# A change to a kernel

A Trainium2 kernel in Tile. Each change is traced through the code before it is run; then its result is given, and at the end why.

## The inputs

From the reference program:

~~~python
D_MODEL = 1024
BATCH = 1
SEQ = 512
DEPTH = 1
D_MIX = D_MODEL
HEAD_SIZE = 64
RWKV_DIM = D_MIX // 2
RWKV_HEADS = RWKV_DIM // HEAD_SIZE
POOL_DIM = D_MIX - RWKV_DIM
POOL_WINDOWS = (2, 4, 8, 16)
POOL_GROUPS = len(POOL_WINDOWS)
POOL_GROUP_DIM = POOL_DIM // POOL_GROUPS
DECAY_LORA = max(32, int(round(1.8 * D_MODEL ** 0.5 / 32)) * 32)
AAA_LORA = max(32, int(round(1.8 * D_MODEL ** 0.5 / 32)) * 32)
GATE_LORA = max(32, int(round(0.6 * D_MODEL ** 0.8 / 32)) * 32)
N_DIR = 2
RWKV_IN = 3 * RWKV_DIM + N_DIR * DECAY_LORA + N_DIR * AAA_LORA + GATE_LORA
D_IN = RWKV_IN + POOL_DIM
RWKV_SPLITS = (RWKV_DIM, 2 * RWKV_DIM, 3 * RWKV_DIM,
               3 * RWKV_DIM + N_DIR * DECAY_LORA,
               3 * RWKV_DIM + N_DIR * DECAY_LORA + N_DIR * AAA_LORA)
GN_EPS = 64e-5
RMS_EPS = 1e-5
N_KEYS = 128
N_EXPERTS = N_KEYS * N_KEYS
PEER_HEADS = 8
PEER_TOPK = 16
PEER_QDIM = 256
PEER_KHALF = PEER_QDIM // 2
PEER_BLOCK = 128
DEPTH_2 = 2
CHUNK = 64
def setup_inputs(seed=0):
    out = dict(first_inputs(seed))
    for name, value in second_inputs(seed + 1).items():
        if name != "x":
            out[name + "_2"] = value
    return out
def setup_inputs(seed=0):
    import zlib
    import numpy as np
    out = dict(_drawn_inputs(seed))
    spreads = {}
    factors = {'mem_norm_2': 8.0,
     'gla_gate_b_2': 3.506,
     'gla_out_norm_2': 13.565,
     'mem_qk_norm_2': 8.0,
     'conv_b_2': 2.848}
    for name, (base, spread) in spreads.items():
        noise = np.random.default_rng([zlib.crc32(name.encode()), seed]).standard_normal(out[name].shape)
        drawn = base * np.exp(spread * noise) if base else spread * noise
        out[name] = __import__('jax').numpy.asarray(drawn.astype(out[name].dtype))
    for name, factor in factors.items():
        out[name] = (out[name] * factor).astype(out[name].dtype)
    return out
~~~

## The kernel

This version passes the check below. Parts that the changes do not touch are left out, as marked.

~~~python
from contextlib import ExitStack
import math
import numpy as np
import concourse.bass as bass
import concourse.tile as tile
from concourse import mybir
F32 = mybir.dt.float32
F32R = mybir.dt.float32r
BF16 = mybir.dt.bfloat16
U32 = mybir.dt.uint32
AF = mybir.ActivationFunctionType
ALU = mybir.AluOpType
AX = mybir.AxisListType
PSUM = bass.MemoryType.PSUM
D = 1024
S = 512
NT = 4
KD = D // 128
# ... lines 19 to 22 left out
    return np.concatenate(out, axis=1)
# ... lines 24 to 29 left out
        self.parts, self.at, self.n = [], {}, 0
# ... lines 31 to 36 left out
        self.at[name] = self.n
        self.n += c
    def array(self):
        return np.concatenate(self.parts, axis=1)
def layout1(i):
# ... lines 42 to 75 left out
    lv = np.zeros((64, 2, 64), f)
# ... lines 77 to 91 left out
    at, n, parts = {}, 0, []
    for k, v in c.items():
        at[k] = (n, v.shape[1])
# ... lines 95 to 100 left out
def mm3(nc, out, l, r, start, stop):
    nc.tensor.matmul(out=out, lhsT=l[0], rhs=r[0], start=start, stop=False)
    nc.tensor.matmul(out=out, lhsT=l[0], rhs=r[1], start=False, stop=False)
    nc.tensor.matmul(out=out, lhsT=l[1], rhs=r[0], start=False, stop=stop)
# ... lines 105 to 108 left out
    V = nc.vector
# ... lines 110 to 112 left out
    V.reciprocal(out=r, in_=r)
    V.tensor_tensor(out=t, in0=m, in1=r, op=ALU.mult)
    V.scalar_tensor_tensor(out=t, in0=t, scalar=-0.5, in1=r, op0=ALU.mult, op1=ALU.mult)
    V.scalar_tensor_tensor(out=t, in0=t, scalar=1.5, in1=r, op0=ALU.add, op1=ALU.mult)
# ... lines 117 to 126 left out
def transpose_split(g, xn, hT, tb, ps, tag):
    nc = g.nc
    for h in range(2):
        pt = ps.tile([128, 4, 128], F32, tag=tag, name="ptr")
# ... lines 131 to 133 left out
def norm_hT(g, w_row, eps, hT, ps, tag, src=None, side="left", tiles=range(4)):
    nc, tc = g.nc, g.tc
    rt = dict(side=side, reuse_waits="tile")
    with tc.tile_pool(name="nrmw", bufs=1, **rt) as pw, tc.tile_pool(name="nrm", bufs=2, **rt) as p, \
            tc.tile_pool(name="nrms", bufs=4, **rt) as small:
        wbc = pw.tile([128, D], F32, name="wbc")
        nc.sync.dma_start(out=wbc, in_=w_row.partition_broadcast(128))
        for tb in tiles:
# ... lines 142 to 171 left out
def mixer(g, I):
    nc, tc = g.nc, g.tc
    V, A, G = nc.vector, nc.scalar, nc.gpsimd
    es = ExitStack()
    with es:
# ... lines 177 to 181 left out
        at, ca = g.at["pv1"], g.at["cst1"]
# ... lines 183 to 191 left out
        V.tensor_tensor(out=c0, in0=pvt[:, at["mu0"]:at["mu0"] + 16], in1=pvt[:, at["mu1"]:at["mu1"] + 16], op=ALU.add)
        V.tensor_scalar(out=c0, in0=c0, scalar1=-1.0, scalar2=1.0, op0=ALU.mult, op1=ALU.add)
        w.oka = kp.tile([128, 4], F32, name="oka")
        V.tensor_scalar(out=w.oka, in0=pvt[:, at["k_a"]:at["k_a"] + 4], scalar1=-1.0, scalar2=1.0, op0=ALU.mult, op1=ALU.add)
# ... lines 196 to 202 left out
        w.ps = es.enter_context(tc.tile_pool(name="w_ps", bufs=2, space=PSUM))
        w.pi = es.enter_context(tc.tile_pool(name="w_pi", bufs=2, space=PSUM))
        w.pr = es.enter_context(tc.tile_pool(name="w_pr", bufs=1, space=PSUM))
        mid = es.enter_context(ExitStack())
        with ExitStack() as tmp, tc.tile_pool(name="m_h", bufs=1, side="right") as hp, tc.tile_pool(name="m_w", bufs=WINB, side="right") as wp, \
                tc.tile_pool(name="m_ps", bufs=3, space=PSUM) as pm:
# ... lines 209 to 222 left out
            with tc.tile_pool(name="m_t", bufs=1, side="right") as tp:
# ... lines 224 to 230 left out
                for b in ORDER:
# ... lines 232 to 244 left out
                    if b < 16:
# ... lines 246 to 275 left out
                        if 10 <= b < 14:
# ... lines 277 to 280 left out
                            for d, src in ((0, dst), (1, vr)):
                                pt = w.pr.tile([128, 4, 128], F32, tag="r", name="ptr")
# ... lines 283 to 336 left out
        rt = dict(side="right", reuse_waits="tile")
# ... lines 338 to 345 left out
        w.pc = es.enter_context(tc.tile_pool(name="w_pc", bufs=1, space=PSUM, reuse_waits="tile"))
# ... lines 347 to 373 left out
        for tb in range(NT):
            acc[0, tb] = (w.ps, w.pi)[tb // 2].tile([128, S], F32, tag="pi"[tb // 2], name="acc")
        out_terms(0, early, True, False)
        for tb in range(3):
# ... lines 378 to 384 left out
        for tb in range(NT):
# ... lines 386 to 392 left out
        for tb in range(NT):
            nc.sync.dma_start(out=g.x[:, tb], in_=I["x"][tb * 128:(tb + 1) * 128, :])
            for half in range(2):
                xs = g.x[:, tb, half * 512:(half + 1) * 512]
# ... lines 397 to 409 left out
RAWB, WINB = 2, 3
def wkv_keys(g, w, h, kt, kk):
    nc = g.nc
    V, A = nc.vector, nc.scalar
# ... lines 414 to 416 left out
        V.tensor_scalar(out=kk[:, jj], in0=kt[:, jj], scalar1=w.col("k_k", j), scalar2=None, op0=ALU.mult)
        sq = w.e.tile([128, S], F32, tag="u2", name="sq")
        A.activation(out=sq, in_=kk[:, jj], func=AF.Square)
        p = w.ps.tile([128, S], F32, tag="p", name="p")
        nc.tensor.matmul(out=p, lhsT=w.bo, rhs=sq, start=True, stop=True)
        V.tensor_scalar(out=m[:, jj], in0=p, scalar1=1e-24, scalar2=None, op0=ALU.max)
# ... lines 423 to 425 left out
    V.tensor_tensor(out=kk, in0=kk, in1=r, op=ALU.mult)
    for jj in range(2):
        nc.sync.dma_start(out=g.rkk[2 * h + jj, :, 2], in_=kk[:, jj])
def wkv_set(g, w, j, pool, apool, bpool):
    P = Ctx()
# ... lines 431 to 437 left out
def wkv_load(g, w, j, pool, apool):
    P = wkv_set(g, w, j, pool, apool, w.b)
# ... lines 440 to 443 left out
def wkv_terms(g, w, j, spill=None):
    nc = g.nc
    V, A, G = nc.vector, nc.scalar, nc.gpsimd
    tp, ps, col = w.e, w.ps, w.col
    P = None if spill is not None else wkv_set(g, w, j, w.p, w.a, tp)
# ... lines 449 to 461 left out
    A.activation(out=y0, in_=sg, func=AF.Exp, scale=-CE)
    u = tp.tile([128, 2, S], F32, tag="u", name="u")
    A.activation(out=u, in_=y0, func=AF.Ln)
    W = tp.tile([128, 2, S], F32, tag="W", name="W")
    for d in range(2):
        V.scalar_tensor_tensor(out=u[:, d], in0=sg[:, d], scalar=CE, in1=u[:, d], op0=ALU.mult, op1=ALU.add)
        V.scalar_tensor_tensor(out=sg[:, d], in0=u[:, d], scalar=1.0, in1=y0[:, d], op0=ALU.subtract, op1=ALU.mult, reverse0=True)
        G.tensor_copy(out=w.w1[:, d, ::64], in_=sg[:, d, ::64])
        G.memset(sg[:, d, ::64], 0.0)
        V.tensor_tensor_scan(out=W[:, d], data0=sg[:, d], data1=w.w1[:, d], initial=0.0, op0=ALU.mult, op1=ALU.add)
    A.activation(out=u, in_=W, func=AF.Ln)
    A.activation(out=u, in_=u, func=AF.Exp, scale=-1.0)
    kd, bT = sg, a
    for d in range(2):
        A.activation(out=kd[:, d], in_=a[:, d], func=AF.Identity, scale=col("k_a", j), bias=w.oka[:, j:j + 1])
        G.tensor_tensor(out=kd[:, d], in0=k[d], in1=kd[:, d], op=ALU.mult)
        G.tensor_tensor(out=bT[:, d], in0=kk[d], in1=a[:, d], op=ALU.mult)
    for d in range(2):
        V.tensor_tensor(out=y0[:, d], in0=W[:, d], in1=u[:, d], op=ALU.mult)
        V.scalar_tensor_tensor(out=y0[:, d], in0=y0[:, d], scalar=2.0, in1=u[:, d], op0=ALU.subtract, op1=ALU.mult, reverse0=True)
    G.tensor_copy(out=w.WC[j], in_=W[:, :, 63::64])
# ... lines 483 to 486 left out
        V.scalar_tensor_tensor(out=AR[:, :, 1:64], in0=k3[:, :, 1:], scalar=-1.0, in1=W3[:, :, 0:63], op0=ALU.mult, op1=ALU.mult)
        V.tensor_scalar(out=AR[:, :, 0], in0=k3[:, :, 0], scalar1=-1.0, scalar2=None, op0=ALU.mult)
# ... lines 489 to 492 left out
        (G if d else V).tensor_tensor(out=AR[:, :, 64:128], in0=chunks(r[d]), in1=W3, op=ALU.mult)
# ... lines 494 to 497 left out
    G.tensor_tensor(out=s, in0=kd[:, 0], in1=kd[:, 1, ::-1], op=ALU.add)
    V.scalar_tensor_tensor(out=s, in0=r[0], scalar=col("r_k", j), in1=s, op0=ALU.mult, op1=ALU.mult)
    p = ps.tile([128, S], F32, tag="p", name="p")
    nc.tensor.matmul(out=p, lhsT=w.bo, rhs=s, start=True, stop=True)
    A.activation(out=s, in_=p, func=AF.Copy)
# ... lines 503 to 506 left out
    V, A = nc.vector, nc.scalar
# ... lines 508 to 521 left out
def wkv_inverse(g, w, P):
    nc = g.nc
    V, A, G = nc.vector, nc.scalar, nc.gpsimd
    ps, ip, mp = w.pi, w.i, w.m
# ... lines 526 to 533 left out
    X = ip.tile([128, 16, 16], F32, tag="X", name="X")
# ... lines 535 to 540 left out
        V.tensor_tensor(out=pr[:, 0:t, 0:t], in0=X[:, 0:t, t:t + 1].rearrange("p s o -> p o s").to_broadcast([128, t, t]),
                        in1=Tb[:, 0:t, 0:t].rearrange("p s c -> p c s"), op=ALU.mult)
        V.tensor_reduce(out=Tb[:, t, 0:t], in_=pr[:, 0:t, 0:t], axis=AX.X, op=ALU.add)
    Tt = ip.tile([128, 16, 16], F32, tag="Tt", name="Tt")
    G.tensor_copy(out=Tt, in_=Tb.rearrange("p s t -> p t s"))
# ... lines 546 to 558 left out
    for lv in range(2):
# ... lines 560 to 575 left out
def wkv_chain(g, w, P):
    nc = g.nc
    V, A, G = nc.vector, nc.scalar, nc.gpsimd
    pc, j = w.pc, P.j
    E = [slice(0, 64), slice(64, 128)]
    P.oT = w.g.tile([128, S], F32, tag="oT", name="oT", bufs=2)
    po = Z = None
# ... lines 583 to 586 left out
    for i in range(8):
        if i % 4 == 0:
            Z = w.z.tile([128, 4, 2, 2, 64], F32, tag="Z", name="Z")
# ... lines 590 to 597 left out
            po = pc.tile([128, 2, 4, 64], F32, tag="o", name="o")
# ... lines 599 to 608 left out
        for e, q in enumerate(E):
            for d in range(2):
                nc.tensor.matmul(out=po[q, d, i % 4], lhsT=z[q, e, d], rhs=P.AR[d][q, i, 64:128], start=(i % 4 == 0 and d == 0), stop=False)
# ... lines 612 to 630 left out
        for e, q in enumerate(E):
            for d in range(2):
                nc.tensor.matmul(out=po[q, d, i % 4], lhsT=z[:, e, d], rhs=P.sc[:, d, i, e, 64:128],
                                 start=False, stop=(i % 4 == 3 and d == 1))
        if i == 3:
            A.activation(out=P.oT[:, 0:256], in_=po[:, 0], func=AF.Copy)
            A.activation(out=P.oT[:, :255:-1].rearrange("p (c t) -> p c t", c=4), in_=po[:, 1], func=AF.Copy)
        elif i == 7:
            f = P.oT[:, 256:512].rearrange("p (c t) -> p c t", c=4)
            b = P.oT[:, 255::-1].rearrange("p (c t) -> p c t", c=4)
            V.tensor_tensor(out=f, in0=po[:, 0], in1=f, op=ALU.add)
            V.tensor_tensor(out=b, in0=po[:, 1], in1=b, op=ALU.add)
def wkv_out(g, w, P):
    nc = g.nc
    V, A, G = nc.vector, nc.scalar, nc.gpsimd
    ps, tp, j, o = w.pr, w.g, P.j, P.oT
# ... lines 647 to 652 left out
    G.tensor_tensor(out=bn, in0=bn, in1=vt, op=ALU.mult)
    p = ps.tile([128, S], F32, tag="r", name="p")
    nc.tensor.matmul(out=p, lhsT=w.bo, rhs=o, start=True, stop=True)
    V.scalar_tensor_tensor(out=o, in0=p, scalar=-1.0 / 64, in1=o, op0=ALU.mult, op1=ALU.add)
    m = tp.tile([128, S], F32, tag="m", name="m")
    A.activation(out=m, in_=o, func=AF.Square)
    p = ps.tile([128, S], F32, tag="r", name="p")
    nc.tensor.matmul(out=p, lhsT=w.bo, rhs=m, start=True, stop=True)
    V.tensor_scalar(out=m, in0=p, scalar1=1.0 / 64, scalar2=64e-5, op0=ALU.mult, op1=ALU.add)
# ... lines 662 to 664 left out
    V.tensor_tensor(out=r, in0=o, in1=r, op=ALU.mult)
    A.activation(out=r, in_=r, func=AF.Identity, scale=w.col("lnw", j), bias=w.col("lnb", j))
    V.tensor_tensor(out=r, in0=r, in1=bn, op=ALU.add)
    V.tensor_tensor(out=r, in0=r, in1=gt, op=ALU.mult)
# ... lines 669 to 679 left out
def layout2(i):
# ... lines 681 to 694 left out
    at, n, parts = {}, 0, []
    for k, v in c.items():
        at[k] = (n, v.shape[1])
        n += v.shape[1]
        parts.append(v)
    o["cst2"] = np.concatenate(parts, axis=1)
    return o, {"cst2": at}
def topk16(V, vals, idx, src, tmp):
    V.max(out=vals[:, 0:8], in_=src)
    V.max_index(out=idx[:, 0:8], in_max=vals[:, 0:8], in_values=src)
    V.match_replace(out=tmp, in_to_replace=vals[:, 0:8], in_values=src, imm_value=-3.0e38)
    V.max(out=vals[:, 8:16], in_=tmp)
    V.max_index(out=idx[:, 8:16], in_max=vals[:, 8:16], in_values=tmp)
def peer(g, I):
    nc, tc = g.nc, g.tc
    V, A, G = nc.vector, nc.scalar, nc.gpsimd
    es = ExitStack()
    with es:
        hp = es.enter_context(tc.tile_pool(name="p_h", bufs=1))
# ... lines 714 to 725 left out
        G.iota(iota, pattern=[[1, 128]], base=0, channel_multiplier=0, allow_small_or_imprecise_dtypes=True)
        with tc.tile_pool(name="p_q", bufs=1) as qp:
            vals = qp.tile([128, NT, 16, 16], F32, name="vals")
            idx = qp.tile([128, NT, 16, 16], U32, name="idx")
            with tc.tile_pool(name="p_n", bufs=2) as np_, tc.tile_pool(name="p_n1", bufs=1) as n1, \
                    tc.tile_pool(name="p_ns", bufs=4) as small, \
                    tc.tile_pool(name="p_w", bufs=3) as wp, tc.tile_pool(name="p_ps", bufs=2, space=PSUM) as ps:
                wbc = n1.tile([128, D], F32, name="wbc")
                nc.sync.dma_start(out=wbc, in_=I["nw"][1:2, :].partition_broadcast(128))
                keys = n1.tile([128, 16, 128], F32, name="keys")
                nc.sync.dma_start(out=keys, in_=I["keys_l"].rearrange("p (a b) -> p a b", a=16))
                for tb in range(NT):
                    xn = h3 if tb == 3 else np_.tile([128, D], F32, tag="xn", name="xn")
                    norm_rows(g, g.x[:, tb], wbc, 1e-5, xn, small)
                    transpose_split(g, xn, hT, tb, ps, "tr")
                for b in range(16):
                    hi, lo = load_split(g, wp, I["wq_l"][:, b * 1024:(b + 1) * 1024], [128, 1024], "wq", G)
                    p = ps.tile([128, S], F32, tag="mm", name="pmm")
                    for k in range(KD):
                        mm3(nc, p, (hi[:, k * 128:(k + 1) * 128], lo[:, k * 128:(k + 1) * 128]), (hT[0][:, k], hT[1][:, k]),
# ... lines 746 to 748 left out
                    p = ps.tile([128, NT, 128], F32, tag="sc", name="psc")
                    for tb in range(NT):
                        nc.tensor.matmul(out=p[:, tb], lhsT=q[:, tb * 128:(tb + 1) * 128], rhs=keys[:, b], start=True, stop=True)
                    s = np_.tile([128, NT, 128], F32, tag="s", name="s")
                    A.activation(out=s, in_=p, func=AF.Copy)
                    for tb in range(NT):
                        tmp = np_.tile([128, 128], F32, tag="tmp", name="tmp")
                        topk16(V, vals[:, tb, b], idx[:, tb, b], s[:, tb], tmp)
            gp = es.enter_context(tc.tile_pool(name="p_g", bufs=EARLY, side="right"))
            gls = {}
            def first(j):
                hi, lo = load_split(g, up, I["u_l"][j], [128, 1024], "u", G if j < EARLY else V)
                p = sp_.tile([128, TD], F32, tag="S", name="S")
                for k in range(KD):
                    mm3(nc, p, (hi[:, k * 128:(k + 1) * 128], lo[:, k * 128:(k + 1) * 128]), (hT[0][:, k, 0:TD], hT[1][:, k, 0:TD]),
# ... lines 764 to 779 left out
            with tc.tile_pool(name="p_t", bufs=2) as tp, tc.tile_pool(name="p_t1", bufs=1) as t1, \
                    tc.tile_pool(name="p_tp", bufs=2, space=PSUM) as ps, tc.tile_pool(name="p_ta", bufs=1, space=PSUM) as pa:
# ... lines 782 to 790 left out
                for tb in range(NT):
# ... lines 792 to 807 left out
                    V.tensor_tensor(out=ga, in0=sc, in1=sc[:, :, 0:1].to_broadcast([128, 8, 16]), op=ALU.subtract)
                    A.activation(out=ga, in_=ga, func=AF.Exp)
                    sm = tp.tile([128, 8], F32, tag="sm", name="sm")
                    V.tensor_reduce(out=sm, in_=ga, axis=AX.X, op=ALU.add)
                    V.reciprocal(out=sm, in_=sm)
                    V.tensor_tensor(out=ga, in0=ga, in1=sm[:, :, None].to_broadcast([128, 8, 16]), op=ALU.mult)
# ... lines 814 to 818 left out
                    p = ps.tile([128, 4, 128], F32, tag="pb", name="t4")
# ... lines 820 to 822 left out
                    ts = slice(tb * 128, (tb + 1) * 128)
# ... lines 824 to 838 left out
                V.tensor_tensor(out=ab[:, 1], in0=posT, in1=pro, op=ALU.subtract)
                for s_, (src, dst) in enumerate(((i1T, i1s), (i2T, i2s))):
                    acc = pa.tile([128, S], F32, tag=f"acc{s_}", name=f"acc{s_}")
                    mks = []
                    for q in range(18):
                        if q < 16:
                            pb = ps.tile([128, S], F32, tag="pb", name="pb")
# ... lines 846 to 855 left out
                p = ps.tile([128, 4, 128], F32, tag="pb", name="t4")
                nc.tensor.transpose(out=p[:, 0], in_=cf, identity=g.ident)
                V.tensor_copy(out=code3, in_=p[:, 0])
        with tc.tile_pool(name="p_r", bufs=3) as rp, tc.tile_pool(name="p_st", bufs=2) as stp, \
                tc.tile_pool(name="p_rp", bufs=3, space=PSUM) as ps:
            for c in range(TD // WCH):
                st = stp.tile([128, 128, WCH], F32, tag="st", name="st")
                for t0 in range(0, WCH, 4):
                    L = rp.tile([128, 4, 128], F32, tag="L", name="L")
                    R = rp.tile([128, 4, 128], F32, tag="R", name="R")
                    p = ps.tile([128, 4, 128], F32, tag="w", name="w")
# ... lines 867 to 885 left out
        one = es.enter_context(tc.tile_pool(name="p_one", bufs=1))
# ... lines 887 to 891 left out
        def gather(n):
            s = n % 128
            r = rows.tile([128, D], F32, tag="r", name="r")
            G.indirect_dma_start(out=r, out_offset=None, in_=I["u_r" if n < 128 else "v_r"],
                                 in_offset=bass.IndirectOffsetOnAxis(ap=code3[:, s:s + 1], axis=0))
            if n < 128:
                V.scalar_tensor_tensor(out=junk, in0=r, scalar=1.0, in1=h3, op0=ALU.mult, op1=ALU.mult,
                                       accum_out=dots[:, s:s + 1])
# ... lines 900 to 912 left out
        with tc.manual_schedule(engines={mybir.EngineType.Pool}):
            for j in range(128):
                gs = list(range(gathered(j), gathered(j + 1)))
                for n in gs[:1]:
# ... lines 917 to 924 left out
                G.tensor_tensor(out=vl[:, 0:at_], in0=vraw[:, 0:at_], in1=vh[:, 0:at_].bitcast(F32), op=ALU.subtract)
                if at_ < 1024:
                    V.tensor_tensor(out=vl[:, at_:], in0=vraw[:, at_:], in1=vh[:, at_:].bitcast(F32), op=ALU.subtract)
                for n in gs[1:]:
# ... lines 929 to 940 left out
                if 128 - LAST <= j < 127:
                    continue
                for tb in range(NTD):
                    ts = slice(tb * 128, (tb + 1) * 128)
                    for q, (ah, al, vh, vl) in enumerate(held):
                        for h in range(2):
                            hs = slice(h * 512, (h + 1) * 512)
                            mm3(nc, acc[tb][h], (ah[:, ts], al[:, ts]), (vh[:, hs], vl[:, hs]), j == 0,
# ... lines 949 to 953 left out
        with tc.tile_pool(name="p_fs", bufs=4) as small:
            wbc = rows.tile([128, D], F32, tag="r", name="wbc")
            nc.sync.dma_start(out=wbc, in_=I["nw"][2:3, :].partition_broadcast(128))
            for tb in (3, 0, 1, 2):
                src = out3
                if tb < 3:
                    src = rows.tile([128, D], F32, tag="r", name="src")
                    for h in range(2):
                        hs = slice(h * 512, (h + 1) * 512)
                        V.tensor_tensor(out=src[:, hs], in0=acc[tb][h], in1=g.x[:, tb, hs], op=ALU.add)
                norm_rows(g, src, wbc, 1e-5, g.x[:, tb], small)
NFF = 22
# ... lines 966 to 968 left out
def _rows(w, blocks):
    return np.concatenate([_cols(np.concatenate([w[:, a:a + m] for a, m in bl], axis=1), [(0, sum(m for _, m in bl))])
                           for bl in blocks], axis=1)
def layout3(i):
    f = np.float32
    o, at = {}, {}
# ... lines 975 to 978 left out
    o["lamv"] = i["diff_lambda_2"][0].reshape(1, 256)
# ... lines 980 to 988 left out
    for q in range(2):
        pk.add(f"dqk{q}", np.tile(i["diff_qk_norm_2"][0, q], 2))
        for l in range(2):
            pk.add(f"mqk{l}{q}", np.tile(i["mem_qk_norm_2"][l, q], 2))
    pk.add("don", i["diff_out_norm_2"][0])
# ... lines 994 to 1009 left out
    return o, at
def setup3(g, I):
    nc = g.nc
    nv = I["pv3"].shape[1]
# ... lines 1014 to 1019 stand in the diff
    nc.gpsimd.tensor_scalar(out=rs, in0=rs, scalar1=1.0 / w, scalar2=eps, op0=ALU.mult, op1=ALU.add)
    nc.gpsimd.tensor_tensor(out=rs, in0=rs, in1=g.negh[:, 0:1].to_broadcast([128, n]), op=ALU.pow)
def load_w(g, wp, src, n, pool):
    nc = g.nc
    raw = wp.tile([128, n], F32, tag="raw", name="raw", bufs=3)
    nc.sync.dma_start(out=raw, in_=src)
    hi = wp.tile([128, n], F32R, tag="wh", name="wh")
    lo = wp.tile([128, n], F32R, tag="wl", name="wl")
    split(nc, hi, lo, raw, nc.gpsimd if pool else None)
    return hi, lo
def project(g, wT, hT, width, wp, ps, evac, tiles=range(4)):
    nc = g.nc
    ws = [load_w(g, wp, wT[:, k * width:(k + 1) * width], width, k % 2) for k in range(KD)]
    for tb in tiles:
        p = ps.tile([128, width], F32, tag="pj", name="pj")
        t = slice(tb * 128, (tb + 1) * 128)
        for k in range(KD):
            mm3(nc, p, (hT[0][:, k, t], hT[1][:, k, t]), ws[k], k == 0, k == KD - 1)
        evac(tb, p)
# ... lines 1039 to 1045 stand in the diff
    for mt in range(2):
        xt = p.tile([128, D], F32, tag="xin", name="xin", bufs=1)
        nc.sync.dma_start(out=xt, in_=I["mem"][mt * 128:(mt + 1) * 128, :])
        xn = p.tile([128, D], F32, tag="xn", name="xn", bufs=1)
        norm_rows(g, xt, wbc, EPS2, xn, small)
        transpose_split(g, xn, mT, mt, pool["pw"], "pw")
    q = [pool[n].tile([128, 512], F32, tag=n, name=f"pkv{mt}") for mt, n in enumerate(("po", "oT"))]
    for k in range(KD):
        w = load_split(g, p, I[f"w_kv{l}"][k * 128:(k + 1) * 128, :], [128, 512], "wk", G if k % 2 else None)
        for mt in range(2):
            t = slice(mt * 128, (mt + 1) * 128)
            mm3(nc, q[mt], (mT[0][:, k, t], mT[1][:, k, t]), w, k == 0, k == KD - 1)
    for mt in range(2):
        t = slice(mt * 128, (mt + 1) * 128)
        A.activation(out=vm[:, mt], in_=q[mt][:, 256:512], func=AF.Copy)
        sq = p.tile([128, 256], F32, tag="sqm", name="sqm")
        A.activation(out=sq, in_=q[mt][:, 0:256], func=AF.Square)
        rs = small.tile([128, 4], F32, tag="rs4", name="rs4")
        head_rstd(g, small, rs, heads(sq), 4, 64, EPS2)
        V.tensor_tensor(out=heads(sq), in0=heads(q[mt][:, 0:256]), in1=rs[:, :, None].to_broadcast([128, 4, 64]), op=ALU.mult)
# ... lines 1066 to 1074 stand in the diff
    nc = g.nc
    V, A, G = nc.vector, nc.scalar, nc.gpsimd
    sq = tp.tile([128, 256], F32, tag="msq", name="msq")
    A.activation(out=sq, in_=v, func=AF.Square)
    rs = small.tile([128, 4], F32, tag="rs4", name="rs4")
    head_rstd(g, small, rs, heads(sq), 4, 64, EPS2)
    V.tensor_tensor(out=heads(sq), in0=heads(v), in1=rs[:, :, None].to_broadcast([128, 4, 64]), op=ALU.mult)
    pt = ps.tile([128, 2, 128], F32, tag="pt", name="pt")
    for j in range(2):
        nc.tensor.transpose(out=pt[:, j], in_=sq[:, j * 128:(j + 1) * 128], identity=g.ident)
    A.activation(out=mqT[:, :, tb * 128:(tb + 1) * 128], in_=pt, func=AF.Copy, scale=gs)
def cross(g, l, qT, kz, vm, yT, tp, small, pool):
    nc = g.nc
    V, A, G = nc.vector, nc.scalar, nc.gpsimd
    for j in range(2):
# ... lines 1090 to 1104 stand in the diff
            pt = pool["pw"].tile([128, 2, 2, 128], F32, tag="pw", name="ptt")
            for e in range(2):
                for mt in range(2):
                    nc.tensor.transpose(out=pt[:, e, mt], in_=pe[:, e, mt * 128:(mt + 1) * 128], identity=g.ident)
            for e in range(2):
                A.activation(out=PT[e][:, :, t], in_=pt[:, e], func=AF.Copy)
        po = pool["oT"].tile([128, S], F32, tag="oT", name="pom")
        for e in range(2):
            for mt in range(2):
# ... lines 1114 to 1136 stand in the diff
    g.tiles = range(4) if l else (3, 0, 1, 2)
# ... lines 1138 to 1152 stand in the diff
            with tc.tile_pool(name="l_m", bufs=2, reuse_waits="tile") as p:
                memory_kv(g, I, l, kz, vm, p, small, pool)
            yp = pool_("l_y", 1)
            last = (3, 4, 5) if l else (4, 5)
            return {k: tuple(hT[q][:, k] for q in range(2)) if k in last else
                    tuple(yp.tile([128, S], F32R, name=f"y{k}{q}") for q in range(2)) for k in range(8)}
        (gla if l else diff)(g, I, l, es, hT, mem, kz, vm, mqT, gs, wp, tp, small, pool)
    conv_ffn(g, I, l)
# ... lines 1161 to 1189 stand in the diff
                qk = tp.tile([128, 256], F32, tag="qk", name="qk")
                A.activation(out=qk, in_=p[:, 0:256], func=AF.Copy)
                A.activation(out=vN[:, tb, h], in_=p[:, 256:384], func=AF.Copy)
                sq = tp.tile([128, 256], F32, tag="sq", name="sq")
                A.activation(out=sq, in_=qk, func=AF.Square)
                rs = small.tile([128, 4], F32, tag="rsq", name="rsq")
                head_rstd(g, small, rs, heads(sq), 4, 64, EPS2)
                V.tensor_tensor(out=heads(sq), in0=heads(qk), in1=rs[:, :, None].to_broadcast([128, 4, 64]), op=ALU.mult)
# ... lines 1198 to 1207 stand in the diff
            oT = pool["oT"].tile([128, S], F32, tag="oT", name="oT")
            for tb in range(NT):
                t = slice(tb * 128, (tb + 1) * 128)
                n = (tb + 1) * 128
                ex = tp.tile([128, 2, 512], F32, tag="big", name="ex")
# ... lines 1213 to 1227 stand in the diff
                p = pool["pw"].tile([128, 4, 128], F32, tag="pw", name="pw")
                for u in range(tb + 1):
                    nc.tensor.transpose(out=p[:, u], in_=w[:, u * 128:(u + 1) * 128], identity=g.ident)
                wT = tp.tile([128, 4, 128], F32, tag="wT", name="wT")
                A.activation(out=wT[:, 0:tb + 1], in_=p[:, 0:tb + 1], func=AF.Copy)
                po = pool["po"].tile([128, 128], F32, tag="po", name="po")
                for u in range(tb + 1):
                    nc.tensor.matmul(out=po, lhsT=wT[:, u], rhs=vN[:, u, h], start=(u == 0), stop=(u == tb))
                o = tp.tile([128, 128], F32, tag="o", name="o")
                s1 = small.tile([128, 1], F32, tag="s1", name="s1")
                A.activation(out=o, in_=po, func=AF.Square, accum_out=s1)
                G.tensor_scalar(out=s1, in0=s1, scalar1=1.0 / 128, scalar2=EPS2, op0=ALU.mult, op1=ALU.add)
                G.tensor_tensor(out=s1, in0=s1, in1=g.negh[:, 0:1], op=ALU.pow)
# ... lines 1241 to 1247 stand in the diff
            A.activation(out=v, in_=p, func=AF.Copy)
            mem_queries(g, l, tb, v, mqT, tp, small, pool["pt"], gs)
        project(g, I["w_d_l"][:, 0:KD * 256], hT, 256, wp, pool["pj"], mq, g.tiles)
        proj(0)
        yT = mem()
# ... lines 1253 to 1258 left out
        for h in range(6):
            bs = tp.tile([128, 640], F32, tag="bs", name="bs", bufs=1)
            lh = tab[:, h:h + 1].to_broadcast([32, 128])
            for a, n in ((0, 512), (512, 128)):
                p = pool["lg"].tile([128, 512], F32, tag="lg", name="pb")
# ... lines 1264 to 1269 left out
        cross(g, l, mqT, kz, vm, yT, tp, small, pool)
# ... lines 1271 to 1274 left out
        out_part(g, yT, I[f"w_out{l}"], [0, 1, 2, 3, 6, 7], wp, pool["pj"])
        out_part(g, yT, I[f"w_out{l}"], [4, 5], wp, pool["pj"])
def gla(g, I, l, es, hT, mem, kz, vm, mqT, gs_, wp, tp, small, pool):
    nc, tc = g.nc, g.tc
    V, A, G = nc.vector, nc.scalar, nc.gpsimd
    if True:
# ... lines 1281 to 1289 left out
        nc.sync.dma_start(out=gon, in_=I["gon"].partition_broadcast(128).rearrange("p o d -> p (o d)"))
        glT = ap.tile([16, S], F32, name="glT")
        gs = ap.tile([128, NT, 4, 192], F32, name="gs")
        def mq(tb, p):
            v = tp.tile([128, 272], F32, tag="mv", name="mv")
            A.activation(out=v, in_=p, func=AF.Copy)
            pt = pool["pt"].tile([16, 128], F32, tag="pt", name="ptg")
            nc.tensor.transpose(out=pt, in_=v[:, 0:16], identity=g.ident)
            A.activation(out=glT[:, tb * 128:(tb + 1) * 128], in_=pt, func=AF.Copy)
            mem_queries(g, l, tb, v[:, 16:272], mqT, tp, small, pool["pt"], gs_)
        def gates():
            es_ = []
            for h in range(4):
                px = pool["lg"].tile([96, S], F32, tag="lg", name="px")
# ... lines 1304 to 1306 left out
                A.activation(out=cs[h], in_=px, func=AF.Identity, bias=g.c3(f"gb{h}")[0:96])
                A.activation(out=e, in_=cs[h], func=AF.Abs)
            for e in es_:
                A.activation(out=e, in_=e, func=AF.Exp, scale=-1.0)
            for e in es_:
                A.activation(out=e, in_=e, func=AF.Ln, bias=1.0)
            for h in range(4):
                e, x = es_[h], cs[h]
                V.scalar_tensor_tensor(out=e, in0=x, scalar=0.0, in1=e, op0=ALU.min, op1=ALU.subtract)
                V.tensor_tensor_scan(out=x, data0=rs_[0:96], data1=e, initial=0.0, op0=ALU.mult, op1=ALU.add)
            for h in range(4):
                A.activation(out=dec[h], in_=chunks(cs[h])[:, :, 63:64].rearrange("p c o -> p (c o)"), func=AF.Exp, scale=1.0 / 16)
        def rproj(q):
            def evac(tb, p):
                o = gs[:, tb, 2 * q:2 * q + 2]
# ... lines 1322 to 1324 left out
            project(g, I["w_g_l"][:, o:o + KD * 384], hT, 384, wp, pool["pj"], evac, g.tiles)
        def proj(h):
            def evac(tb, p):
# ... lines 1328 to 1330 left out
                pt = pool["pt"].tile([96, 2, 128], F32, tag="pt", name="ptq")
                for q in range(2):
                    nc.tensor.transpose(out=pt[:, q], in_=t[:, 96 * q:96 * q + 96], identity=g.ident)
                for q in range(2):
                    A.activation(out=qk[h % 2][q][:, tb * 128:(tb + 1) * 128], in_=pt[:, q], func=AF.Copy, scale=(1.0 if q else 96 ** -0.5))
            o = KD * (272 + 768 + 384 * h)
            project(g, I["w_g_l"][:, o:o + KD * 384], hT, 384, wp, pool["pj"], evac, g.tiles)
        def attend(h):
# ... lines 1339 to 1344 left out
            A.activation(out=qe, in_=cs[h], func=AF.Exp, scale=1.0 / 16)
            A.activation(out=ki, in_=cs[h], func=AF.Exp, scale=-1.0 / 16)
            c3 = chunks(cs[h])
            V.tensor_tensor(out=chunks(kt), in0=c3[:, :, 63:64].to_broadcast([96, 8, 64]), in1=c3, op=ALU.subtract)
            A.activation(out=kt, in_=kt, func=AF.Exp, scale=1.0 / 16)
# ... lines 1350 to 1355 left out
            pf = pool["lg"].tile([128, 4, 128], F32, tag="lg", name="pf")
            for tb in range(NT):
                t = slice(tb * 128, (tb + 1) * 128)
                nc.tensor.matmul(out=pf[:, tb], lhsT=ke[:, t], rhs=qi[:, t], start=True, stop=True)
            for e_ in range(2):
                r = slice(64 * e_, 64 * e_ + 64)
                A.activation(out=sc[r, :, r], in_=pf[r, :, r], func=AF.Copy)
            pp = pool["lg"].tile([128, 4, 128], F32, tag="lg", name="pp")
            for tb in range(NT):
                t = slice(tb * 128, (tb + 1) * 128)
                nc.tensor.matmul(out=pp[:, tb], lhsT=ki[:, t], rhs=qe[:, t], start=True, stop=True)
            V.copy_predicated(out=sc, mask=pm, data=pp)
            kn = tp.tile([128, NT, 96], F32, tag="kn", name="kn")
            p = pool["pw"].tile([128, NT, 96], F32, tag="pw", name="pk")
            for tb in range(NT):
# ... lines 1371 to 1373 left out
            for tb in range(NT):
                v = vN[:, tb, h]
                po = pool["po"].tile([128, 192], F32, tag="po", name="po")
                for e_ in range(2):
                    r = slice(64 * e_, 64 * e_ + 64)
                    c = 2 * tb + e_
                    nc.tensor.matmul(out=po[r], lhsT=qe[:, c * 64:(c + 1) * 64], rhs=st, start=True, stop=False)
# ... lines 1381 to 1386 left out
                nc.tensor.matmul(out=po, lhsT=sc[:, tb], rhs=v, start=False, stop=True)
                s1 = small.tile([128, 1], F32, tag="s1", name="s1")
                jk = tp.tile([128, 192], F32, tag="jk", name="jk", bufs=1)
                A.activation(out=jk, in_=po, func=AF.Square, accum_out=s1)
                G.tensor_scalar(out=s1, in0=s1, scalar1=1.0 / 192, scalar2=EPS2, op0=ALU.mult, op1=ALU.add)
                G.tensor_tensor(out=s1, in0=s1, in1=g.negh[:, 0:1], op=ALU.pow)
                V.scalar_tensor_tensor(out=gs[:, tb, h], in0=po, scalar=s1, in1=gs[:, tb, h], op0=ALU.mult, op1=ALU.mult)
        def outT(j):
            for u in range(3):
                p = pool["oT"].tile([128, S], F32, tag="oT", name="oT")
                for tb in range(NT):
                    fl = gs[:, tb].rearrange("p h d -> p (h d)")
                    c = (3 * j + u) * 128
                    nc.tensor.transpose(out=p[:, tb * 128:(tb + 1) * 128], in_=fl[:, c:c + 128], identity=g.ident)
                split(nc, yT[3 * j + u][0], yT[3 * j + u][1], p)
        project(g, I["w_g_l"][:, 0:KD * 272], hT, 272, wp, pool["pj"], mq, g.tiles)
        rproj(0)
        rproj(1)
        yT = mem()
        ap = es.enter_context(tc.tile_pool(name="g_b", bufs=1, reuse_waits="tile"))
        vN = ap.tile([128, NT, 4, 192], F32, name="vN")
# ... lines 1408 to 1418 left out
        cross(g, l, mqT, kz, vm, yT, tp, small, pool)
# ... lines 1420 to 1427 left out
        out_part(g, yT, I[f"w_out{l}"], [6, 7, 0, 1, 2], wp, pool["pj"])
        out_part(g, yT, I[f"w_out{l}"], [3, 4, 5], wp, pool["pj"])
def conv_ffn(g, I, l):
    nc, tc = g.nc, g.tc
    V, A, G = nc.vector, nc.scalar, nc.gpsimd
    rt = dict(reuse_waits="tile")
    with ExitStack() as es:
        yp = es.enter_context(tc.tile_pool(name="f_y", bufs=1, **rt))
        yT = (yp.tile([128, NFF, S], F32R, name="fTh"), yp.tile([128, NFF, S], F32R, name="fTl"))
        hT = g.hT
        with tc.tile_pool(name="f_w", bufs=3, side="right", **rt) as wp, tc.tile_pool(name="f_t", bufs=2, side="right", **rt) as tp, \
                tc.tile_pool(name="f_tr", bufs=2, space=PSUM, **rt) as pt, tc.tile_pool(name="f_ps", bufs=4, space=PSUM, **rt) as ps:
            norm_hT(g, I["nw2"][3 * l + 1:3 * l + 2, :], EPS2, hT, pt, "tr")
            dp = es.enter_context(tc.tile_pool(name="f_d", bufs=DN_LAST, **rt))
            for b in range(NFF):
                ws, ups = [], []
                for q in range(2):
                    o = (2 * b + q) * 1024
                    ws.append(load_split(g, wp, I[f"w_up{l}"][:, o:o + 1024], [128, 1024], "wu", G if q else None))
                    ups.append(ps.tile([128, S], F32, tag="up", name="pu"))
                for t in (slice(0, 384), slice(384, 512)) if b == 0 else (slice(0, 512),):
                    for (hi, lo), p in zip(ws, ups):
                        for k in range(KD):
                            mm3(nc, p[:, t], (hi[:, k * 128:(k + 1) * 128], lo[:, k * 128:(k + 1) * 128]), (hT[0][:, k, t], hT[1][:, k, t]),
                                k == 0, k == KD - 1)
                cc = []
                for q, p in enumerate(ups):
                    c = tp.tile([128, S], F32, tag=f"c{q}", name=f"c{q}")
                    ch = q * NFF + b
                    A.activation(out=c, in_=p, func=AF.Identity, scale=g.c3(f"cw{l}2", ch), bias=g.c3(f"cb{l}", ch))
                    V.scalar_tensor_tensor(out=c[:, 1:], in0=p[:, :S - 1], scalar=g.c3(f"cw{l}1", ch), in1=c[:, 1:], op0=ALU.mult, op1=ALU.add)
                    V.scalar_tensor_tensor(out=c[:, 2:], in0=p[:, :S - 2], scalar=g.c3(f"cw{l}0", ch), in1=c[:, 2:], op0=ALU.mult, op1=ALU.add)
# ... lines 1460 to 1462 left out
                split(nc, yT[0][:, b], yT[1][:, b], cc[0])
        with tc.tile_pool(name="f_pd", bufs=1, space=PSUM, **rt) as ps:
            acc = [[ps.tile([128, 512], F32, name=f"dn{half}{tb}") for tb in range(NT)] for half in (1, 0)][::-1]
            for half in range(2):
                hs = slice(half * 512, (half + 1) * 512)
                ks = list(range(NFF))
                groups = [[k] for k in ks[:NFF - DN_LAST * half]] + ([ks[NFF - DN_LAST:]] if half else [])
                for gr in groups:
                    ws = {}
                    for k in gr:
                        raw = dp.tile([128, 512], F32, tag="raw", name="raw", bufs=2)
                        nc.sync.dma_start(out=raw, in_=I[f"w_dn{l}"][k * 128:(k + 1) * 128, hs])
                        ws[k] = tuple(dp.tile([128, 512], F32R, tag=f"wd{q}", name=f"wd{q}") for q in range(2))
                        split(nc, *ws[k], raw, G if k % 2 else None)
                    for tb in range(NT):
                        t = slice(tb * 128, (tb + 1) * 128)
                        for k in gr:
                            mm3(nc, acc[half][tb], (yT[0][:, k, t], yT[1][:, k, t]), ws[k], k == 0, k == NFF - 1)
                for tb in range(NT):
                    xs = g.x[:, tb, hs]
                    V.tensor_tensor(out=xs, in0=acc[half][tb], in1=xs, op=ALU.add)
# ... lines 1484 to 1486 left out
    arrays, at = {}, {}
# ... lines 1488 to 1492 left out
def build(nc, tc, I, out, at):
    g = Ctx()
    g.nc, g.tc, g.at = nc, tc, at
    with ExitStack() as es:
        g.es = es
        g.cpool = es.enter_context(tc.tile_pool(name="const", bufs=1))
        dp = es.enter_context(tc.tile_pool(name="dram", bufs=1, space=bass.MemoryType.DRAM))
# ... lines 1500 to 1508 left out
        for tb in range(NT):
# ... lines 1510 to 1513 left out
    arrays, at = layout(inputs)
# ... lines 1515 to 1521 left out
~~~

## The check

Each version is built for the chip and then run in the instruction-level simulator with its race detector on. The run must end, and the outputs must be finite and agree with the reference within bounds. A version can fail by a data race, a semaphore race, a deadlock, NaN or inf, wrong values, a read of memory that it has not written, or a refusal by the build. The simulator fills memory that was never written with NaN and refuses most reads of bytes that still belong to an earlier tile. Tile gives a tile its slot at its first write; tiles of one tag take their slots in the order in which the code first writes them, while other ready work may be reordered; a deadlock over slots is found when the kernel is built.

## Change 1, to the kernel above

~~~diff
--- before.py
+++ after.py
@@ -1014,6 +1014,26 @@
     g.pv3 = g.cpool.tile([128, nv], F32, name="pv3t")
     nc.sync.dma_start(out=g.pv3, in_=I["pv3"])
     g.c3 = lambda name, j=0: g.pv3[:, g.at["pv3"][name] + j:g.at["pv3"][name] + j + 1]
+    V, A = nc.vector, nc.scalar
+    lam_init = 0.8 - 0.6 * math.exp(-0.3 * 0)
+    g.nlam = g.cpool.tile([128, 1], F32, name="nlam")
+    with g.tc.tile_pool(name="lam", bufs=1) as tp:
+        lv = tp.tile([128, 4, 64], F32, name="lv")
+        nc.sync.dma_start(out=lv, in_=I["lamv"].partition_broadcast(128).rearrange("p o (a b) -> p (o a) b", a=4))
+        lp = tp.tile([128, 2, 64], F32, name="lp")
+        V.tensor_tensor(out=lp, in0=lv[:, 0:4:2], in1=lv[:, 1:4:2], op=ALU.mult)
+        le = tp.tile([128, 2], F32, name="le")
+        V.tensor_reduce(out=le, in_=lp, axis=AX.X, op=ALU.add)
+        A.activation(out=le, in_=le, func=AF.Exp)
+        V.tensor_tensor(out=g.nlam, in0=le[:, 1:2], in1=le[:, 0:1], op=ALU.subtract)
+        V.tensor_scalar(out=g.nlam, in0=g.nlam, scalar1=-lam_init, scalar2=None, op0=ALU.add)
+    g.don = g.cpool.tile([128, 1], F32, name="don")
+    V.tensor_scalar(out=g.don, in0=g.c3("don"), scalar1=1.0 - lam_init, scalar2=None, op0=ALU.mult)
+    g.dq = g.cpool.tile([128, 1], F32, name="dq")
+    V.tensor_scalar(out=g.dq, in0=g.c3("dqk0"), scalar1=0.125, scalar2=None, op0=ALU.mult)
+    g.mqg = [g.cpool.tile([128, 1], F32, name=f"mqg{l}") for l in range(2)]
+    for l in range(2):
+        V.tensor_scalar(out=g.mqg[l], in0=g.c3(f"mqk{l}0"), scalar1=0.125, scalar2=None, op0=ALU.mult)
 def head_rstd(g, small, rs, sq, n, w, eps):
     nc = g.nc
     nc.vector.tensor_reduce(out=rs, in_=sq, axis=AX.X, op=ALU.add)
@@ -1039,7 +1059,6 @@
 def memory_kv(g, I, l, kz, vm, p, small, pool):
     nc, tc = g.nc, g.tc
     V, A, G = nc.vector, nc.scalar, nc.gpsimd
-    G.memset(kz, 0.0)
     mT = tuple(p.tile([128, KD, 256], F32R, name=f"mT{q}", bufs=1) for q in range(2))
     wbc = p.tile([128, D], F32, name="mwbc", bufs=1)
     nc.sync.dma_start(out=wbc, in_=I["nw2"][3 * l + 2:3 * l + 3, :].partition_broadcast(128))
@@ -1066,9 +1085,7 @@
         pt = pool["pw"].tile([128, 2, 128], F32, tag="pw", name="pt")
         for j in range(2):
             nc.tensor.transpose(out=pt[:, j], in_=sq[:, j * 128:(j + 1) * 128], identity=g.ident)
-        for e in range(2):
-            r = slice(64 * e, 64 * e + 64)
-            A.activation(out=kz[r, :, e, t], in_=pt[r], func=AF.Copy, scale=g.c3(f"mqk{l}1")[r])
+        A.activation(out=kz[:, :, t], in_=pt, func=AF.Copy, scale=g.c3(f"mqk{l}1"))
 def heads(ap, d=64):
     return ap.rearrange("p (h d) -> p h d", d=d)
 def mem_queries(g, l, tb, v, mqT, tp, small, ps, gs):
@@ -1090,15 +1107,17 @@
         PT = [tp.tile([128, 2, S], F32, tag="big", name="PT") for e in range(2)]
         for tb in range(NT):
             t = slice(tb * 128, (tb + 1) * 128)
-            p = pool["lg"].tile([128, 2, 256], F32, tag="lg", name="lgm")
-            nc.tensor.matmul(out=p, lhsT=qT[:, j, t], rhs=kz[:, j], start=True, stop=True)
+            p = [pool["lg"].tile([128, 256], F32, tag="lg", name="lgm") for e in range(2)]
             mx = small.tile([128, 2], F32, tag="mx2", name="mx2")
-            V.tensor_reduce(out=mx, in_=p, axis=AX.X, op=ALU.max)
+            for e in range(2):
+                r = slice(64 * e, 64 * e + 64)
+                nc.tensor.matmul(out=p[e], lhsT=qT[r, j, t], rhs=kz[r, j], start=True, stop=True)
+                V.tensor_reduce(out=mx[:, e:e + 1], in_=p[e], axis=AX.X, op=ALU.max)
             V.tensor_scalar(out=mx, in0=mx, scalar1=-1.0, scalar2=None, op0=ALU.mult)
             pe = tp.tile([128, 2, 256], F32, tag="mid", name="pe")
             sm = small.tile([128, 2], F32, tag="sm2", name="sm2")
             for e in range(2):
-                A.activation(out=pe[:, e], in_=p[:, e], func=AF.Exp, bias=mx[:, e:e + 1], accum_out=sm[:, e:e + 1])
+                A.activation(out=pe[:, e], in_=p[e], func=AF.Exp, bias=mx[:, e:e + 1], accum_out=sm[:, e:e + 1])
             V.reciprocal(out=sm, in_=sm)
             for e in range(2):
                 V.tensor_scalar(out=pe[:, e], in0=pe[:, e], scalar1=sm[:, e:e + 1], scalar2=None, op0=ALU.mult)
@@ -1114,23 +1133,29 @@
                 nc.tensor.matmul(out=po[64 * e:64 * e + 64], lhsT=vm[:, mt, (2 * j + e) * 64:(2 * j + e + 1) * 64],
                                  rhs=PT[e][:, mt], start=(mt == 0), stop=(mt == 1))
         split(nc, yT[6 + j][0], yT[6 + j][1], po)
+OUT_COLS = (slice(0, 384), slice(384, 768), slice(768, 1024))
 def out_part(g, yT, w, ks, wp, ps):
     nc = g.nc
+    few = 3 * len(ks) <= LW
     ws = {}
-    both = 2 * len(ks) <= 8
-    for half in range(2):
+    def part(tb, c):
+        t = slice(tb * 128, (tb + 1) * 128)
+        p = ps.tile([128, 384], F32, tag="pj", name="po")[:, 0:c.stop - c.start]
         for k in ks:
-            ws[k, half] = load_w(g, wp, w[k * 128:(k + 1) * 128, half * 512:(half + 1) * 512], 512, k % 2)
-        if both and half == 0:
-            continue
+            mm3(nc, p, (yT[k][0][:, t], yT[k][1][:, t]), ws[k, c.start], k == ks[0], k == ks[-1])
+        xs = g.x[:, tb, c]
+        nc.vector.tensor_tensor(out=xs, in0=p, in1=xs, op=ALU.add)
+    for c in OUT_COLS:
+        for k in ks:
+            ws[k, c.start] = load_w(g, wp, w[k * 128:(k + 1) * 128, c], c.stop - c.start, k % 2)
+        if not few:
+            for tb in range(NT):
+                part(tb, c)
+    if few:
         for tb in range(NT):
-            t = slice(tb * 128, (tb + 1) * 128)
-            for hf in range(2) if both else (half,):
-                p = ps.tile([128, 512], F32, tag="pj", name="po")
-                for k in ks:
-                    mm3(nc, p, (yT[k][0][:, t], yT[k][1][:, t]), ws[k, hf], k == ks[0], k == ks[-1])
-                xs = g.x[:, tb, hf * 512:(hf + 1) * 512]
-                nc.vector.tensor_tensor(out=xs, in0=p, in1=xs, op=ALU.add)
+            for c in OUT_COLS:
+                part(tb, c)
+LW = 9
 def layer(g, I, l):
     nc, tc = g.nc, g.tc
     V, A, G = nc.vector, nc.scalar, nc.gpsimd
@@ -1138,15 +1163,14 @@
     with ExitStack() as es:
         pool_ = lambda n, b, **k: es.enter_context(tc.tile_pool(name=n, bufs=b, reuse_waits="tile", **k))
         hT = g.hT
-        wp = pool_("l_w", 8, side="right")
+        wp = pool_("l_w", LW, side="right")
         pool = {n: pool_("l_p" + n, b, space=PSUM) for n, b in (("lg", 2), ("pw", 1), ("po", 1), ("oT", 1), ("pt", 1), ("pj", 2))}
         norm_hT(g, I["nw2"][3 * l:3 * l + 1, :], EPS2, hT, pool["lg"], "lg", side="right", tiles=g.tiles)
         yp = pool_("l_k", 1)
-        kz = yp.tile([128, 2, 2, 256], F32, name="kz")
+        kz = yp.tile([128, 2, 256], F32, name="kz")
         vm = yp.tile([128, 2, 256], F32, name="vm")
         mqT = yp.tile([128, 2, S], F32, name="mqT")
-        gs = yp.tile([128, 1], F32, name="gs")
-        V.tensor_scalar(out=gs, in0=g.c3(f"mqk{l}0"), scalar1=0.125, scalar2=None, op0=ALU.mult)
+        gs = g.mqg[l]
         tp = pool_("l_t", 2)
         small = pool_("l_s", 6)
         def mem():
@@ -1161,29 +1185,11 @@
 def diff(g, I, l, es, hT, mem, kz, vm, mqT, gs, wp, tp, small, pool):
     nc, tc = g.nc, g.tc
     V, A, G = nc.vector, nc.scalar, nc.gpsimd
-    lam_init = 0.8 - 0.6 * math.exp(-0.3 * l)
     if True:
         ap = es.enter_context(tc.tile_pool(name="d_a", bufs=1, reuse_waits="tile"))
-        lv = ap.tile([128, 4, 64], F32, name="lv")
-        nc.sync.dma_start(out=lv, in_=I["lamv"].partition_broadcast(128).rearrange("p o (a b) -> p (o a) b", a=4))
-        lp = ap.tile([128, 2, 64], F32, name="lp")
-        V.tensor_tensor(out=lp, in0=lv[:, 0:4:2], in1=lv[:, 1:4:2], op=ALU.mult)
-        le = ap.tile([128, 2], F32, name="le")
-        V.tensor_reduce(out=le, in_=lp, axis=AX.X, op=ALU.add)
-        A.activation(out=le, in_=le, func=AF.Exp)
-        nlam = ap.tile([128, 1], F32, name="nlam")
-        V.tensor_tensor(out=nlam, in0=le[:, 1:2], in1=le[:, 0:1], op=ALU.subtract)
-        V.tensor_scalar(out=nlam, in0=nlam, scalar1=-lam_init, scalar2=None, op0=ALU.add)
-        don = ap.tile([128, 1], F32, name="don")
-        V.tensor_scalar(out=don, in0=g.c3("don"), scalar1=1.0 - lam_init, scalar2=None, op0=ALU.mult)
-        dq = ap.tile([128, 1], F32, name="dq")
-        V.tensor_scalar(out=dq, in0=g.c3("dqk0"), scalar1=0.125, scalar2=None, op0=ALU.mult)
         vN = ap.tile([128, NT, 6, 128], F32, name="vN")
         qT = [ap.tile([128, S], F32, name=f"qT{i}") for i in range(2)]
-        kT = [ap.tile([128, 2, S], F32, name=f"kT{i}") for i in range(2)]
-        for i in range(2):
-            G.memset(kT[i][0:64, 1], 0.0)
-            G.memset(kT[i][64:128, 0], 0.0)
+        kT = [ap.tile([128, S], F32, name=f"kT{i}") for i in range(2)]
         def proj(h):
             def evac(tb, p):
                 t = slice(tb * 128, (tb + 1) * 128)
@@ -1198,10 +1204,8 @@
                 pt = pool["pt"].tile([128, 2, 128], F32, tag="pt", name="ptq")
                 for q in range(2):
                     nc.tensor.transpose(out=pt[:, q], in_=sq[:, q * 128:(q + 1) * 128], identity=g.ident)
-                A.activation(out=qT[h % 2][:, t], in_=pt[:, 0], func=AF.Copy, scale=dq)
-                for m in range(2):
-                    r = slice(64 * m, 64 * m + 64)
-                    A.activation(out=kT[h % 2][r, m, t], in_=pt[r, 1], func=AF.Copy, scale=g.c3("dqk1")[r])
+                A.activation(out=qT[h % 2][:, t], in_=pt[:, 0], func=AF.Copy, scale=g.dq)
+                A.activation(out=kT[h % 2][:, t], in_=pt[:, 1], func=AF.Copy, scale=g.c3("dqk1"))
             o = KD * (256 + 384 * h)
             project(g, I["w_d_l"][:, o:o + KD * 384], hT, 384, wp, pool["pj"], evac, g.tiles)
         def attend(h):
@@ -1213,15 +1217,16 @@
                 mx = small.tile([128, 2], F32, tag="mx", name="mx")
                 sm = small.tile([128, 2], F32, tag="sm", name="sm")
                 for m in range(2):
+                    r = slice(64 * m, 64 * m + 64)
                     p = pool["lg"].tile([128, 512], F32, tag="lg", name="lg")
-                    nc.tensor.matmul(out=p[:, 0:n], lhsT=qT[h % 2][:, t], rhs=kT[h % 2][:, m, 0:n], start=True, stop=True)
+                    nc.tensor.matmul(out=p[:, 0:n], lhsT=qT[h % 2][r, t], rhs=kT[h % 2][r, 0:n], start=True, stop=True)
                     V.tensor_tensor_reduce(out=ex[:, m, 0:n], in0=p[:, 0:n], in1=T[:, h, 512 - n:512], scale=1.0, scalar=-3.0e38,
                                            op0=ALU.add, op1=ALU.max, accum_out=mx[:, m:m + 1])
                 V.tensor_scalar(out=mx, in0=mx, scalar1=-1.0, scalar2=None, op0=ALU.mult)
                 for m in range(2):
                     A.activation(out=ex[:, m, 0:n], in_=ex[:, m, 0:n], func=AF.Exp, bias=mx[:, m:m + 1], accum_out=sm[:, m:m + 1])
                 V.reciprocal(out=sm, in_=sm)
-                V.tensor_tensor(out=sm[:, 1:2], in0=sm[:, 1:2], in1=nlam, op=ALU.mult)
+                V.tensor_tensor(out=sm[:, 1:2], in0=sm[:, 1:2], in1=g.nlam, op=ALU.mult)
                 w = tp.tile([128, 512], F32, tag="mid", name="w")
                 V.tensor_scalar(out=w[:, 0:n], in0=ex[:, 0, 0:n], scalar1=sm[:, 0:1], scalar2=None, op0=ALU.mult)
                 V.scalar_tensor_tensor(out=w[:, 0:n], in0=ex[:, 1, 0:n], scalar=sm[:, 1:2], in1=w[:, 0:n], op0=ALU.mult, op1=ALU.add)
@@ -1241,7 +1246,7 @@
                 V.tensor_scalar(out=o, in0=po, scalar1=s1, scalar2=None, op0=ALU.mult)
                 nc.tensor.transpose(out=oT[:, t], in_=o, identity=g.ident)
             of = tp.tile([128, S], F32, tag="of", name="of", bufs=1)
-            A.activation(out=of, in_=oT, func=AF.Copy, scale=don)
+            A.activation(out=of, in_=oT, func=AF.Copy, scale=g.don)
             split(nc, yT[h][0], yT[h][1], of, G)
         def mq(tb, p):
             v = tp.tile([128, 256], F32, tag="mv", name="mv")
~~~

### Trace

1. Inventory in diff order.
- `setup3`: five `g.cpool` tiles (`nlam`, `don`, `dq`, `mqg0`, `mqg1`), plus a temporary pool `lam` with `lv`, `lp`, `le`.
- `memory_kv`: the memset of `kz` goes, and one full-partition copy fills the smaller `kz`.
- `cross`: two `[128, 256]` tiles of tag `lg` replace one `[128, 2, 256]`. The contraction is over 64 rows.
- `out_part`: three column slices replace two halves. `few` replaces `both`, and `LW = 9`.
- `layer`: pool `l_w` has 9 slots, `kz` is `[128, 2, 256]`, and `gs` is `g.mqg[l]`.
- `diff`: constants are removed, `kT` is `[128, S]` without memsets, and the logits contract over `r`.

2. `setup3`. Are the names written before use? `g.c3` is defined in the line above the insertion, and `pv3` is loaded before that. `lv` comes by DMA from `I["lamv"]`, shape (1, 256), through the same rearrangement that `diff` used. `lp` is written from `lv[:, 0:4:2]` and `lv[:, 1:4:2]`, which are rows 0, 2 and 1, 3. `le` gets both sums, then Exp in place. `nlam` = le1 − le0 − lam_init. All these are tracked Tile accesses, including those across engines.

3. `lam_init` now uses `0` in place of `l`. Does `diff` ever run with l = 1? `(gla if l else diff)` sends only l = 0 there, so 0.8 − 0.6 = 0.2 either way. `g.don`, `g.dq` and `g.mqg[l]` keep the former factors 0.8 and 0.125, and for `mqg` both l values are built.

4. Lifetime. The five tiles come from `const`, opened in `build` and held to its end. The pool already takes `pv3t` in this function. Each gets a distinct name, so the `bufs=1` slots should not be shared. `lam` closes inside the function, and all reads of `lv`, `lp` and `le` are traced before it closes; Tile makes later users of those bytes wait. The call site is left out.

5. Space. Five `[128, 1]` tiles padded to 32 bytes add 160 bytes per partition for the life of `const`. `lam` needs 1024 + 512 + 32 bytes temporarily. In `layer`, `kz` falls from 4096 to 2048 bytes. The `wh` and `wl` slots were 2 × 8 × 2048 = 32768 and are now 2 × 9 × 1536 = 27648, since the widths are 384, 272 and 256. `raw` falls from 3 × 2048 to 3 × 1536. The two `kT` fall from 4096 to 2048 each. The layer phase shrinks. Whether the mixer or the PEER part has 160 bytes to spare cannot be formed from the printed lines.

6. `kz` without its memset. Is every byte that is read written? `A.activation(out=kz[:, :, t], in_=pt, ...)` covers 128 partitions, both j, and 128 columns. For mt = 0, t is 0:128; for mt = 1, 128:256. `cross` reads `kz[r, j]`, all 256 columns. The output and `pt` are both `[128, 2, 128]`. The scale `mqk{l}1` is `np.tile(..., 2)`, so it is valid on all 128 partitions.

7. The meaning of the rows. `pt[:, j]` is the transpose of columns j·128 to j·128 + 127, heads 2j and 2j + 1, so partitions 64e to 64e + 63 hold head 2j + e. `mqT` comes from the same arrangement in `mem_queries`. The old form zeroed the other head's half in a 128-row contraction; the new form contracts only the 64 rows of `r`. The sum is the same, and `PT[e]` still meets `vm` columns `(2 * j + e) * 64`.

8. Are half-array operands legal? `qT[r, j, t]` and `kz[r, j]` both start at partition 0 or 64, and the output starts at partition 0 with M = 128. The Trainium skill's TensorE page takes the row tile from the operands' start partition and allows 0, 32, 64 and 96. Both operands are fp32 and N = 256.

9. Two row tiles can run at once; can they write one PSUM bank? The skill's PSUM page makes that a collision that software must prevent. In `cross`, `p[0]` and `p[1]` are separate tiles of `lg`, whose two slots are padded to a bank each. At tb = 0, e = 0 writes bank A and e = 1 writes bank B. At tb = 1 the new `p[0]` takes A only after the Exp of `p[0]` has read it, and that Exp depends on the old matmul. So the old and new writers of a bank are separated by completed reads. Tb = 3 and the step to j = 1 are the same.

10. Can `cross` deadlock over `lg`? Two tiles are live and two slots exist. First writes go in order e = 0, e = 1. The negated `mx` needs both maxima, and each needs only its own matmul; the next iteration's writes wait on Exp reads that need nothing further from `lg`. Both `mx` columns are written before the `tensor_scalar`. No cycle forms.

11. `diff`. `kT[h % 2][:, t]` is written from `pt[:, 1]` for all four tb in `g.tiles` = (3, 0, 1, 2), so all 512 columns exist. `attend` reads `0:n`, with n = 128 at tb = 0 and 512 at tb = 3. Rows 64m hold map m in both `qT` and `kT`; `dqk0` and `dqk1` are tiled twice. Each m takes a new `lg` tile, m = 0 in one bank and m = 1 in the other, with the `tensor_tensor_reduce` as the reader before reuse. The removed memsets served only the zero halves, which no longer exist.

12. `out_part`, six blocks: `few` = 18 <= 9 is false. For c = 0:384 six pairs are loaded, four tb parts use them, then six more load. Three go to the remaining slots and three wait for the last matmuls of the first slice. The last slice, 768:1024, has 256 columns. For five blocks, 15 > 9, the same path. For `[3, 4, 5]`, `few` = 9 <= 9 is true: nine pairs are held in nine slots at once. For `[4, 5]` six are held. Earlier owners' matmuls precede these in program order, so their slots free themselves. `raw` with 3 slots is freed by each split.

13. Inside `part`, the keys `ws[k, c.start]` 0, 384 and 768 match those stored. The `pj` tile is 1536 bytes, inside one bank; the sliced output has width 384 or 256, as do the weights and `xs`. Start and stop fall on `ks[0]` and `ks[-1]`. Slices cover 0 to 1024 once. `LW` is defined below `out_part` but above any call. `pj` has two slots, each released by its add.

14. Weighing. No printed line yields a fault. The riskiest new access is the pair of 64-row matmuls that can overlap in the array; `p = [pool["lg"].tile(...) for e in range(2)]` and the per-m tile in `attend` give each row tile its own bank. The remaining doubt is the 160 bytes added to `const` in the phases whose totals are left out, and the hidden call site of `setup3`. The forecast is a pass.

Verdict before the run: it passes the check (chance of passing: 87 in 100).

### Result

The version passed the check.

## Why change 1 passed

A near version failed with a data race:

~~~text
PsumBankConflict: PSUM bank conflict (core 0): PE WRITE(lgm_18585) and the earlier PE WRITE(lgm_18585) both use PSUM bank 0, partitions 0-31, and nothing orders them: the earlier instruction is PE instruction #9200 and engine PE is only synchronized with PE instructions through #9188. PSUM collision: two Tensor Engine matmuls from different row tiles (stationary operands at SBUF partitions 0 and 64, tiling mode 64x128) write the same PSUM bank quadrant (partitions 0-127 and 0-127) without ordering. The PE array runs different row tiles of one tiling mode concurrently; on trn2 this is NRT error 1004 (PSUM_COLLISION) at 4 or more fp32 columns per matmul and silently wrong sums at 1-2 columns.
[cut]
~~~

From that version to this one:

~~~diff
--- before.py
+++ after.py
@@ -1108,15 +1108,15 @@
         for tb in range(NT):
             t = slice(tb * 128, (tb + 1) * 128)
-            p = pool["lg"].tile([128, 2, 256], F32, tag="lg", name="lgm")
+            p = [pool["lg"].tile([128, 256], F32, tag="lg", name="lgm") for e in range(2)]
+            mx = small.tile([128, 2], F32, tag="mx2", name="mx2")
             for e in range(2):
                 r = slice(64 * e, 64 * e + 64)
-                nc.tensor.matmul(out=p[:, e], lhsT=qT[r, j, t], rhs=kz[r, j], start=True, stop=True)
-            mx = small.tile([128, 2], F32, tag="mx2", name="mx2")
-            V.tensor_reduce(out=mx, in_=p, axis=AX.X, op=ALU.max)
+                nc.tensor.matmul(out=p[e], lhsT=qT[r, j, t], rhs=kz[r, j], start=True, stop=True)
+                V.tensor_reduce(out=mx[:, e:e + 1], in_=p[e], axis=AX.X, op=ALU.max)
             V.tensor_scalar(out=mx, in0=mx, scalar1=-1.0, scalar2=None, op0=ALU.mult)
             pe = tp.tile([128, 2, 256], F32, tag="mid", name="pe")
             sm = small.tile([128, 2], F32, tag="sm2", name="sm2")
             for e in range(2):
-                A.activation(out=pe[:, e], in_=p[:, e], func=AF.Exp, bias=mx[:, e:e + 1], accum_out=sm[:, e:e + 1])
+                A.activation(out=pe[:, e], in_=p[e], func=AF.Exp, bias=mx[:, e:e + 1], accum_out=sm[:, e:e + 1])
             V.reciprocal(out=sm, in_=sm)
             for e in range(2):
~~~

The easiest place to break is `cross`. Its contraction now runs over `r = slice(64 * e, 64 * e + 64)`, so e = 0 and e = 1 put their stationary operands at partitions 0 and 64, in different row tiles that the PE may run at once. The deciding rule, on the skill's PSUM page and repeated by the message, is that such matmuls must not write one bank quadrant unordered.

The line that keeps this is `p = [pool["lg"].tile([128, 256], F32, tag="lg", name="lgm") for e in range(2)]`. Each tile is padded to a bank, and `lg` has two slots. A slot is reused only after the Exp of its old tile has read it, and that read follows the old matmul.

The near version used one `[128, 2, 256]` tile, 2048 bytes, exactly one bank, written through `out=p[:, e]`. Its message names `lgm_18585` as both writes, in bank 0, from partitions 0 and 64 in mode 64x128. The earlier write is PE instruction #9200, and PE is synchronised with PE instructions only through #9188. Disjoint columns did not help.

`attend` needs the same care. It takes a fresh `lg` tile per m, and `tensor_tensor_reduce` reads it before its slot returns.

The old zero-padded `kz` and `kT` needed none of this, because they contracted all 128 rows.

The trace in hindsight. The forecast was right. Step 9 decided it: it asked whether two row tiles can write one bank and closed the question with the separate `lg` tiles; step 11 did the same for `attend`. 

The recount agrees: 32768 against 27648 bytes for `wh` and `wl`, five constants at 32 bytes making 160, and 18, 15, 9 and 6 against `LW` = 9.

Steps 4 and 5 left two doubts on unprinted lines: the call site of `setup3`, and room for 160 bytes in the other phases. The result settles both for the build and the simulator. A run on a chip is not run; there the case rests on the skill's bank rule.

To carry over. When a full 128-row contraction with zero padding is split into 64-row matmuls at partitions 0 and 64, check that the two do not write one PSUM bank quadrant unordered, for example by giving the two outputs different PSUM banks, with each bank's old tile read before the other row tile writes it. Disjoint columns of one bank are not enough.
